# Causal masking in the stick-breaking attention of the second block: from a mask matmul on the scores to GpSimd selects on the softplus terms and the weights

A Trainium2 kernel in raw Bass, reviewed for correctness before it was run.

## The reference

~~~python
import jax, jax.numpy as jnp
from jax import lax
import numpy as np
import math
D_MODEL = 1024
BATCH = 1
SEQ = 512
DEPTH = 1
CTX_LEN = 256
GRID_W = 64
RET_W = D_MODEL // 2
RET_HEADS = 4
RET_HEAD_DIM = RET_W // RET_HEADS
FOURIER_W = D_MODEL - RET_W
FOURIER_GROUPS = 4
FOURIER_GROUP_DIM = FOURIER_W // FOURIER_GROUPS
MIX_W = RET_W + FOURIER_W
IN_W = 4 * RET_W + FOURIER_W
D_FF = ((8 * D_MODEL // 3 + 127) // 128) * 128
CONV_WIDTH = 3
CHUNK = 128
ROPE_BASE = 10000.0
NORM_EPS = 1e-6
N_MOD = 6
def rms_norm(x, g):
    xf = x.astype(jnp.float32)
    xf = xf * lax.rsqrt(jnp.mean(xf * xf, axis=-1, keepdims=True) + NORM_EPS)
    return xf.astype(x.dtype) * g
def modulate(h, shift, scale):
    return h * (1 + scale) + shift
def adaln(cond, w, b):
    return jnp.split(jax.nn.silu(cond) @ w + b, N_MOD, axis=-1)
def split_heads(t):
    bsz, length, _ = t.shape
    return t.reshape(bsz, length, RET_HEADS, RET_HEAD_DIM).transpose(0, 2, 1, 3).astype(jnp.float32)
def axial_rope(length):
    t = jnp.arange(length)
    row = (t // GRID_W).astype(jnp.float32)
    col = (t % GRID_W).astype(jnp.float32)
    n_freq = RET_HEAD_DIM // 4
    freqs = ROPE_BASE ** (-jnp.arange(n_freq, dtype=jnp.float32) / n_freq)
    ang = jnp.concatenate([row[:, None] * freqs, col[:, None] * freqs], axis=-1)
    return jnp.cos(ang), jnp.sin(ang)
def apply_rope(t, cos, sin):
    half = RET_HEAD_DIM // 2
    t1, t2 = t[..., :half], t[..., half:]
    return jnp.concatenate([t1 * cos - t2 * sin, t1 * sin + t2 * cos], axis=-1)
def retention_scan(q, k, v, log_gamma, init_state, strict):
    bsz, heads, length, dk = q.shape
    dv = v.shape[-1]
    n_chunks = length // CHUNK
    pos = jnp.arange(CHUNK, dtype=jnp.float32)
    diff = pos[:, None] - pos[None, :]
    mask = diff > 0 if strict else diff >= 0
    dmask = jnp.where(mask[None], jnp.exp(jnp.where(mask, diff, 0.0)[None] * log_gamma[:, None, None]), 0.0)
    qc = q.reshape(bsz, heads, n_chunks, CHUNK, dk)
    kc = k.reshape(bsz, heads, n_chunks, CHUNK, dk)
    vc = v.reshape(bsz, heads, n_chunks, CHUNK, dv)
    scores = jnp.einsum('bhncd,bhnmd->bhncm', qc, kc) * dmask[:, None]
    intra = jnp.einsum('bhncm,bhnme->bhnce', scores, vc)
    zeta = jnp.exp((CHUNK - 1 - pos)[None, :] * log_gamma[:, None])
    xi = jnp.exp((pos + 1)[None, :] * log_gamma[:, None])
    kv = jnp.einsum('bhnmd,bhnme->nbhde', kc * zeta[None, :, None, :, None], vc)
    chunk_decay = jnp.exp(CHUNK * log_gamma)[None, :, None, None]
    def step(state, kv_i):
        return state * chunk_decay + kv_i, state
    _, prev = lax.scan(step, init_state, kv)
    cross = jnp.einsum('bhncd,nbhde->bhnce', qc * xi[None, :, None, :, None], prev)
    return (intra + cross).reshape(bsz, heads, length, dv)
def context_states(h_ctx, w_in, lg_f, lg_b):
    kv = h_ctx @ w_in[:, RET_W:3 * RET_W]
    k, v = jnp.split(kv, 2, axis=-1)
    k = split_heads(k) * RET_HEAD_DIM ** -0.5
    v = split_heads(v)
    length = k.shape[2]
    m = jnp.arange(length, dtype=jnp.float32)
    w_f = jnp.exp((length - 1 - m)[None, :] * lg_f[:, None])
    w_b = jnp.exp(m[None, :] * lg_b[:, None])
    s_f = jnp.einsum('bhld,hl,bhle->bhde', k, w_f, v)
    s_b = jnp.einsum('bhld,hl,bhle->bhde', k, w_b, v)
    return s_f, s_b
def fourier_mix(f):
    bsz, length, _ = f.shape
    fg = f.reshape(bsz, length, FOURIER_GROUPS, FOURIER_GROUP_DIM).astype(jnp.float32)
    out = jnp.fft.fft2(fg, axes=(1, 3), norm="ortho").real
    return out.reshape(bsz, length, FOURIER_W).astype(f.dtype)
def token_mixer(h, w_in, w_out, lg_f, lg_b, init_f, init_b, rope):
    proj = h @ w_in
    q, k, v, g, f = jnp.split(proj, [RET_W, 2 * RET_W, 3 * RET_W, 4 * RET_W], axis=-1)
    q = split_heads(q)
    k = split_heads(k) * RET_HEAD_DIM ** -0.5
    v = split_heads(v)
    if rope is not None:
        q = apply_rope(q, *rope)
        k = apply_rope(k, *rope)
    o_f = retention_scan(q, k, v, lg_f, init_f, strict=False)
    flip = lambda t: jnp.flip(t, axis=2)
    o_b = flip(retention_scan(flip(q), flip(k), flip(v), lg_b, init_b, strict=True))
    o = o_f + o_b
    o = o * lax.rsqrt(jnp.mean(o * o, axis=-1, keepdims=True) + NORM_EPS)
    bsz, length = h.shape[0], h.shape[1]
    o = o.transpose(0, 2, 1, 3).reshape(bsz, length, RET_W).astype(h.dtype)
    ret = o * jax.nn.silu(g)
    return jnp.concatenate([ret, fourier_mix(f)], axis=-1) @ w_out
def conv_ffn(h, w_up, conv_w, conv_b, w_down, rows):
    bsz, length, _ = h.shape
    u = (h @ w_up).reshape(bsz, rows, length // rows, 2 * D_FF)
    up = jnp.pad(u, ((0, 0), (0, 0), (1, 1), (0, 0)))
    u = up[:, :, :-2] * conv_w[0] + up[:, :, 1:-1] * conv_w[1] + up[:, :, 2:] * conv_w[2] + conv_b
    a, b = jnp.split(u.reshape(bsz, length, 2 * D_FF), 2, axis=-1)
    return (jax.nn.silu(a) * b) @ w_down
def first_inputs(seed: int = 0) -> dict:
    key = jax.random.key(seed)
    ks = jax.random.split(key, 20)
    nrm = lambda k, shape, s: jax.random.normal(k, shape, jnp.float32) * s
    base = 1.0 - 2.0 ** (-5.0 - jnp.arange(RET_HEADS, dtype=jnp.float32))
    logit = jnp.log(base / (1.0 - base))
    return {
        "x": nrm(ks[0], (BATCH, SEQ, D_MODEL), 1.0),
        "c": nrm(ks[1], (BATCH, D_MODEL), 1.0),
        "ctx": nrm(ks[2], (BATCH, CTX_LEN, D_MODEL), 1.0),
        "c_ctx": nrm(ks[3], (D_MODEL,), 1.0),
        "w_ada": nrm(ks[4], (DEPTH, D_MODEL, N_MOD * D_MODEL), D_MODEL ** -0.5),
        "b_ada": nrm(ks[5], (DEPTH, N_MOD * D_MODEL), 0.02),
        "g_mix_pre": 1.0 + nrm(ks[6], (DEPTH, D_MODEL), 0.05),
        "g_mix_post": 1.0 + nrm(ks[7], (DEPTH, D_MODEL), 0.05),
        "g_ffn_pre": 1.0 + nrm(ks[8], (DEPTH, D_MODEL), 0.05),
        "g_ffn_post": 1.0 + nrm(ks[9], (DEPTH, D_MODEL), 0.05),
        "w_in": nrm(ks[10], (DEPTH, D_MODEL, IN_W), D_MODEL ** -0.5),
        "ret_decay_fwd": logit[None] + nrm(ks[11], (DEPTH, RET_HEADS), 0.1),
        "ret_decay_bwd": logit[None] + nrm(ks[12], (DEPTH, RET_HEADS), 0.1),
        "w_out": nrm(ks[13], (DEPTH, MIX_W, D_MODEL), MIX_W ** -0.5),
        "w_up": nrm(ks[14], (DEPTH, D_MODEL, 2 * D_FF), D_MODEL ** -0.5),
        "conv_w": nrm(ks[15], (DEPTH, CONV_WIDTH, 2 * D_FF), CONV_WIDTH ** -0.5),
        "conv_b": nrm(ks[16], (DEPTH, 2 * D_FF), 0.02),
        "w_down": nrm(ks[17], (DEPTH, D_FF, D_MODEL), D_FF ** -0.5),
    }
def first_block(x, c, ctx, c_ctx, w_ada, b_ada, g_mix_pre, g_mix_post, g_ffn_pre, g_ffn_post,
              w_in, ret_decay_fwd, ret_decay_bwd, w_out, w_up, conv_w, conv_b, w_down):
    seq_len = x.shape[1]
    rows = seq_len // GRID_W
    rope = axial_rope(seq_len)
    ctx_s = ctx
    for layer in range(DEPTH):
        lg_f = jax.nn.log_sigmoid(ret_decay_fwd[layer].astype(jnp.float32))
        lg_b = jax.nn.log_sigmoid(ret_decay_bwd[layer].astype(jnp.float32))
        sh_a, sc_a, gt_a, sh_f, sc_f, gt_f = [m[:, None, :] for m in adaln(c, w_ada[layer], b_ada[layer])]
        csh_a, csc_a, cgt_a, csh_f, csc_f, cgt_f = adaln(c_ctx, w_ada[layer], b_ada[layer])
        h_ctx = modulate(rms_norm(ctx_s, g_mix_pre[layer]), csh_a, csc_a)
        s_f, s_b = context_states(h_ctx, w_in[layer], lg_f, lg_b)
        h_lat = modulate(rms_norm(x, g_mix_pre[layer]), sh_a, sc_a)
        mix = token_mixer(h_lat, w_in[layer], w_out[layer], lg_f, lg_b, s_f, s_b, rope)
        x = x + gt_a * rms_norm(mix, g_mix_post[layer])
        h_ffn = modulate(rms_norm(x, g_ffn_pre[layer]), sh_f, sc_f)
        ffn = conv_ffn(h_ffn, w_up[layer], conv_w[layer], conv_b[layer], w_down[layer], rows)
        x = x + gt_f * rms_norm(ffn, g_ffn_post[layer])
        if layer + 1 < DEPTH:
            zero = jnp.zeros_like(s_f)
            mix_c = token_mixer(h_ctx, w_in[layer], w_out[layer], lg_f, lg_b, zero, zero, None)
            ctx_s = ctx_s + cgt_a * rms_norm(mix_c, g_mix_post[layer])
            h_cffn = modulate(rms_norm(ctx_s, g_ffn_pre[layer]), csh_f, csc_f)
            ffn_c = conv_ffn(h_cffn, w_up[layer], conv_w[layer], conv_b[layer], w_down[layer], 1)
            ctx_s = ctx_s + cgt_f * rms_norm(ffn_c, g_ffn_post[layer])
    return x
CONV_WIDTH_2 = D_MODEL // 2
CONV_KERNEL = 31
N_HEADS = 8
HEAD_DIM = 64
ATT_WIDTH = N_HEADS * HEAD_DIM
N_BRANCH = 2
D_FF_2 = -(-8 * D_MODEL // (3 * 256)) * 256
IN_COLS = 2 * CONV_WIDTH_2 + 3 * ATT_WIDTH + N_BRANCH * D_MODEL
Q_BLOCK = 128
EPS = 1e-6
def rmsnorm(x, g):
    xf = x.astype(jnp.float32)
    y = xf * lax.rsqrt(jnp.mean(xf * xf, axis=-1, keepdims=True) + EPS)
    return (y * g.astype(jnp.float32)).astype(x.dtype)
def layernorm(x, g, b):
    xf = x.astype(jnp.float32)
    mu = jnp.mean(xf, axis=-1, keepdims=True)
    xc = xf - mu
    y = xc * lax.rsqrt(jnp.mean(xc * xc, axis=-1, keepdims=True) + EPS)
    return (y * g.astype(jnp.float32) + b.astype(jnp.float32)).astype(x.dtype)
def causal_depthwise_conv(u, w, b):
    ch = u.shape[-1]
    y = lax.conv_general_dilated(
        u, w[:, None, :].astype(u.dtype), window_strides=(1,), padding=[(CONV_KERNEL - 1, 0)],
        dimension_numbers=("NWC", "WIO", "NWC"), feature_group_count=ch)
    return y + b
def stick_breaking_attention(q, k, v):
    s_len = q.shape[1]
    scale = 1.0 / math.sqrt(q.shape[-1])
    qf = q.astype(jnp.float32) * scale
    kf = k.astype(jnp.float32)
    vf = v.astype(jnp.float32)
    outs = []
    for start in range(0, s_len, Q_BLOCK):
        end = start + Q_BLOCK
        z = jnp.einsum("bqhd,bkhd->bhqk", qf[:, start:end], kf[:, :end])
        t_idx = start + jnp.arange(Q_BLOCK)[:, None]
        s_idx = jnp.arange(end)[None, :]
        causal = s_idx < t_idx
        log_keep = jnp.where(causal, jax.nn.log_sigmoid(-z), 0.0)
        log_after = lax.cumsum(log_keep, axis=3, reverse=True) - log_keep
        a = jnp.where(causal, jnp.exp(jax.nn.log_sigmoid(z) + log_after), 0.0)
        outs.append(jnp.einsum("bhqk,bkhd->bqhd", a, vf[:, :end]))
    return jnp.concatenate(outs, axis=1).astype(q.dtype)
def hybrid_mixer(h, w_in, conv_w, conv_b, conv_ln_g, conv_ln_b, w_conv_out, w_att_out, w_o):
    b, s, _ = h.shape
    proj = h @ w_in
    glu_in, qkv, gates = jnp.split(proj, [2 * CONV_WIDTH_2, 2 * CONV_WIDTH_2 + 3 * ATT_WIDTH], axis=-1)
    u_val, u_gate = jnp.split(glu_in, 2, axis=-1)
    u = u_val * jax.nn.sigmoid(u_gate)
    u = causal_depthwise_conv(u, conv_w, conv_b)
    u = jax.nn.silu(layernorm(u, conv_ln_g, conv_ln_b))
    y_conv = u @ w_conv_out
    qkv = qkv.reshape(b, s, 3, N_HEADS, HEAD_DIM)
    o = stick_breaking_attention(qkv[:, :, 0], qkv[:, :, 1], qkv[:, :, 2])
    y_att = o.reshape(b, s, ATT_WIDTH) @ w_att_out
    g_conv, g_att = jnp.split(gates, 2, axis=-1)
    merged = jax.nn.sigmoid(g_conv) * y_conv + jax.nn.sigmoid(g_att) * y_att
    return merged @ w_o
def swiglu_ffn(h, w_ffn_in, w_ffn_out):
    gate, up = jnp.split(h @ w_ffn_in, 2, axis=-1)
    return (jax.nn.silu(gate) * up) @ w_ffn_out
def _normal(k, shape, scale):
    return jax.random.normal(k, shape, jnp.float32) * scale
def second_inputs(seed: int = 0) -> dict:
    key = jax.random.key(seed)
    ks = jax.random.split(key, 20)
    D = D_MODEL
    return {
        "x": _normal(ks[0], (BATCH, SEQ, D), 1.0),
        "c": _normal(ks[1], (BATCH, D), 1.0),
        "ada_w": _normal(ks[2], (DEPTH, D, 6 * D), D ** -0.5),
        "ada_b": _normal(ks[3], (DEPTH, 6 * D), 0.02),
        "pre_mix_g": 1.0 + _normal(ks[4], (DEPTH, D), 0.02),
        "post_mix_g": 1.0 + _normal(ks[5], (DEPTH, D), 0.02),
        "pre_ffn_g": 1.0 + _normal(ks[6], (DEPTH, D), 0.02),
        "post_ffn_g": 1.0 + _normal(ks[7], (DEPTH, D), 0.02),
        "w_in": _normal(ks[8], (DEPTH, D, IN_COLS), D ** -0.5),
        "conv_w": _normal(ks[9], (DEPTH, CONV_KERNEL, CONV_WIDTH_2), CONV_KERNEL ** -0.5),
        "conv_b": _normal(ks[10], (DEPTH, CONV_WIDTH_2), 0.02),
        "conv_ln_g": 1.0 + _normal(ks[11], (DEPTH, CONV_WIDTH_2), 0.02),
        "conv_ln_b": _normal(ks[12], (DEPTH, CONV_WIDTH_2), 0.02),
        "w_conv_out": _normal(ks[13], (DEPTH, CONV_WIDTH_2, D), CONV_WIDTH_2 ** -0.5),
        "w_att_out": _normal(ks[14], (DEPTH, ATT_WIDTH, D), ATT_WIDTH ** -0.5),
        "w_o": _normal(ks[15], (DEPTH, D, D), D ** -0.5),
        "w_ffn_in": _normal(ks[16], (DEPTH, D, 2 * D_FF_2), D ** -0.5),
        "w_ffn_out": _normal(ks[17], (DEPTH, D_FF_2, D), D_FF_2 ** -0.5),
    }
def second_block(x, c, ada_w, ada_b, pre_mix_g, post_mix_g, pre_ffn_g, post_ffn_g, w_in, conv_w, conv_b,
              conv_ln_g, conv_ln_b, w_conv_out, w_att_out, w_o, w_ffn_in, w_ffn_out):
    c_act = jax.nn.silu(c)
    for l in range(DEPTH):
        mod = c_act @ ada_w[l] + ada_b[l]
        sh1, sc1, ga1, sh2, sc2, ga2 = [m[:, None, :] for m in jnp.split(mod, 6, axis=-1)]
        h = rmsnorm(x, pre_mix_g[l]) * (1.0 + sc1) + sh1
        y = hybrid_mixer(h, w_in[l], conv_w[l], conv_b[l], conv_ln_g[l], conv_ln_b[l],
                         w_conv_out[l], w_att_out[l], w_o[l])
        x = x + ga1 * rmsnorm(y, post_mix_g[l])
        h = rmsnorm(x, pre_ffn_g[l]) * (1.0 + sc2) + sh2
        y = swiglu_ffn(h, w_ffn_in[l], w_ffn_out[l])
        x = x + ga2 * rmsnorm(y, post_ffn_g[l])
    return x
def setup_inputs(seed=0):
    out = dict(first_inputs(seed))
    for name, value in second_inputs(seed + 1).items():
        if name != "x":
            out[name + "_2"] = value
    return out
def reference(
    x, c, ctx, c_ctx, w_ada, b_ada, g_mix_pre, g_mix_post, g_ffn_pre, g_ffn_post, w_in,
    ret_decay_fwd, ret_decay_bwd, w_out, w_up, conv_w, conv_b, w_down, c_2, ada_w_2, ada_b_2,
    pre_mix_g_2, post_mix_g_2, pre_ffn_g_2, post_ffn_g_2, w_in_2, conv_w_2, conv_b_2,
    conv_ln_g_2, conv_ln_b_2, w_conv_out_2, w_att_out_2, w_o_2, w_ffn_in_2, w_ffn_out_2,
):
    x = first_block(
        x, c, ctx, c_ctx, w_ada, b_ada, g_mix_pre, g_mix_post, g_ffn_pre, g_ffn_post, w_in,
        ret_decay_fwd, ret_decay_bwd, w_out, w_up, conv_w, conv_b, w_down,
    )
    return second_block(
        x, c_2, ada_w_2, ada_b_2, pre_mix_g_2, post_mix_g_2, pre_ffn_g_2, post_ffn_g_2, w_in_2,
        conv_w_2, conv_b_2, conv_ln_g_2, conv_ln_b_2, w_conv_out_2, w_att_out_2, w_o_2,
        w_ffn_in_2, w_ffn_out_2,
    )
_drawn_inputs = setup_inputs
def setup_inputs(seed=0):
    import zlib
    import numpy as np
    out = dict(_drawn_inputs(seed))
    spreads = {}
    factors = {'conv_b': 5.012,
     'pre_mix_g_2': 5.974,
     'post_mix_g_2': 6.766,
     'pre_ffn_g_2': 16.84,
     'post_ffn_g_2': 29.122,
     'conv_b_2': 8.0,
     'conv_ln_g_2': 29.369,
     'conv_ln_b_2': 28.141}
    for name, (base, spread) in spreads.items():
        noise = np.random.default_rng([zlib.crc32(name.encode()), seed]).standard_normal(out[name].shape)
        drawn = base * np.exp(spread * noise) if base else spread * noise
        out[name] = __import__('jax').numpy.asarray(drawn.astype(out[name].dtype))
    for name, factor in factors.items():
        out[name] = (out[name] * factor).astype(out[name].dtype)
    return out
~~~

## The kernel before

This version passed the check below.

Parts that the change does not touch are left out, as marked.

~~~python
from contextlib import ExitStack
import numpy as np
import concourse.bass as bass
from concourse import mybir
P = 128
D, L, LC = 1024, 512, 256
KT = D // P
TT, TC = L // P, LC // P
HEADS, HD = 4, 128
RET = HEADS * HD
GROUPS = 4
FF = ((8 * D // 3 + 127) // 128) * 128
FT = FF // P
ROW = 64
NH2, HD2 = 8, 64
CW = 512
CT = CW // P
TAPS = 31
EPS = 1e-6
CH = 2048
NEG = -1e30
C_Q, C_KV, C_F, C_DFT, C_G = 0, 2, 6, 9, (8, 10)
C_OUT = 11
C_UP = 15
C_DOWN = C_UP + FT
C_U = C_DOWN + 12
C_K2, C_V2, C_Q2, C_GATES = C_U + 4, C_U + 6, C_U + 8, C_U + 10
C_MERGE = C_GATES + 8
C_O = C_MERGE + 4
C_UP2 = C_O + 4
C_DOWN2 = C_UP2 + FT
N_CHUNKS = C_DOWN2 + FT // 2
ADA_FIRST = 8
ADA_W = 1024
ADA_GROUPS = 10
STEPS_UP = 24
STEPS_DOWN = STEPS_UP + FT + 12
STEPS = KT * ADA_GROUPS
VECS = [("c", KT), ("cc", KT), ("c2", KT), ("b_ada", 48), ("b_ada2", 48), ("g0", KT), ("p0", KT), ("g1", KT),
        ("p1", KT), ("g2", KT), ("p2", KT), ("g3", KT), ("p3", KT), ("cw", 3 * 2 * FT), ("cb", 2 * FT),
        ("cw2", TAPS * CT), ("cb2", CT), ("lng", CT), ("lnb", CT), ("dec", 2 * HEADS), ("mpos", 2 * TC)]
VAT = {}
# ... lines 43 to 46 left out
NV = _at
B_OUT, B_UP = 0, KT
B_DOWN = B_UP + 2 * FT
B_U = B_DOWN + KT
B_K2, B_V2, B_Q2, B_MERGE = B_U + 8, B_U + 12, B_U + 16, B_U + 20
B_O = B_MERGE + 16
B_UP2 = B_O + KT
B_DOWN2 = B_UP2 + 2 * FT
SHIFT_AT, SCALE_AT, GATE_AT = {1: 8, 2: 32, 3: 56}, {1: 16, 2: 40, 3: 64}, {0: 0, 1: 24, 2: 48, 3: 72}
PAIRS = 2 * NH2
SP_W = 11 * P
GATE_ORDER = (*range(12), "mean", 12, 13, "var", 14, 15)
HALVES = tuple(1 if j in (-1, 5, 10, 16) else 2 for j in range(-1, PAIRS + 1))
TAPS_AT = (2, 7, 4, 10, 5, 5, 7, 8, 5, 5, 7, 6)
GATE_HI_AT, GATE_LO_AT = (-1, 1, 4, 6, 8, 10, 12, 14), (0, 2, 5, 7, 9, 11, 13, 15)
SLOTS = 3
Y_BANKS = {0: (0, 1, 2, 3), 1: (2, 3, 0, 1), 2: (0, 1, 2, 3), 3: (2, 3, 0, 1)}
U_BANKS = (0, 2, 4, 2)
BAND = L + (TT - 1) * P
HALF, FOLD = L // 2, L // 2 + 2
DFT_W = 4 * FOLD
MIX_ORDER = (4, 0, 5, 1, 6, 7, 2, 3)
def build(nc, weights, ada, ada_later, x_t, ctx_t, vecs, rope, band, pos, csd, masks, sel, x_rows, gain_row, out):
    F, R = mybir.dt.float32, mybir.dt.float32r
    ALU, ACT = mybir.AluOpType, mybir.ActivationFunctionType
    mult, add, sub = ALU.mult, ALU.add, ALU.subtract
    stack = ExitStack()
    with stack:
        KB = 1024
        base = [(nc.sbuf_base + 31) // 32 * 32]
        def fix(name, shape, dt=F):
            size = int(np.prod(shape[1:])) * 4
            t = nc.alloc_sbuf_tensor_at(name, shape, dt, offset=base[0])
            base[0] += (size + 31) // 32 * 32
            return t
        def over(name, shape, at, dt=F):
            return nc.alloc_sbuf_tensor_at(name, shape, dt, offset=int(at))
        vec = fix("vec", [P, NV])
        ones = fix("ones", [P, P])
        csil = fix("csil", [P, KT])
        csil2 = fix("csil2", [P, KT])
        rstd = fix("rstd", [P, L])
        scratch = fix("scratch", [P, 2, L])
        ACC_AT = base[0]
# ... lines 91 to 104 left out
        zeta = fix("zeta", [P, 2, HEADS, TC])
        base[0] = (base[0] + 1023) // 1024 * 1024
        xT = fix("xT", [P, KT, L])
        H0 = base[0]
        hH, hL = fix("hH", [P, KT, L], R), fix("hL", [P, KT, L], R)
        W_AT = base[0]
        raw, WH = fix("raw", [P, SLOTS, CH]), fix("WH", [P, SLOTS, CH], R)
        WL = over("WL", [P, SLOTS, CH], W_AT, R)
        HALF_AT = base[0]
        ada_half = fix("ada_half", [P, 2, ADA_W])
        U = base[0]
# ... lines 116 to 138 left out
        decay = (over("decay0", [P, BAND], U + 96 * KB), over("decay1", [P, BAND], U + 56 * KB))
        xsq = over("xsq", [P, KT, L], H0 + 16 * KB)
        xi = over("xi", [P, 2, L], U + 59.5 * KB)
        aF = over("aF", [P, 4, L], U + 63.5 * KB)
        comb = over("comb", [P, L], U + 75.5 * KB)
        oT = over("oT", [P, HEADS, L], U + 77.5 * KB)
        fH, fL = over("fH", [P, GROUPS, L], U, R), over("fL", [P, GROUPS, L], U + 8 * KB, R)
        fcH, fcL = over("fcH", [P, 2, L], U + 16 * KB, R), over("fcL", [P, 2, L], U + 20 * KB, R)
        fold, mixF = over("fold", [P, 2, 2, HALF], U + 24 * KB), over("mixF", [P, 2, L], U + 28 * KB)
        alt, cosT = over("alt", [P, HALF + 1], U + 64 * KB), over("cosT", [P, HALF + 1], U + 65.5 * KB)
        upper = over("upper", [P, 2, HALF], U + 68 * KB)
        middle = over("middle", [P, GROUPS], U + 67 * KB)
        mixH, mixL = over("mixH", [P, KT, L], U + 32 * KB, R), over("mixL", [P, KT, L], U + 48 * KB, R)
        GH, GL = over("GH", [P, FT, L], U, R), over("GL", [P, FT, L], U + 44 * KB, R)
        tmp1 = over("tmp1", [P, 4, L], U)
        tA, tB = over("tA", [P, 2, L], U + 88 * KB), over("tB", [P, 2, L], U + 92 * KB)
        yT = over("yT", [P, KT, L], H0)
        uT, cacc = over("uT", [P, CT, L], U), over("cacc", [P, CT, L], U + 8 * KB)
        q2H, q2L = over("q2H", [P, 4, L], U + 16 * KB, R), over("q2L", [P, 4, L], U + 24 * KB, R)
        k2H, k2L = over("k2H", [P, 4, L], U + 32 * KB, R), over("k2L", [P, 4, L], U + 40 * KB, R)
        v2F = over("v2F", [P, TT, CW], U + 48 * KB)
        maskR = over("maskR", [P, 4, P], U + 56 * KB, R)
        gates, gates_k = over("gates", [P, 10, L], U + 58 * KB), over("gates_k", [P, 2, 4, L], U + 32 * KB)
        spH = over("spH", [P, 2, SP_W], U + 78 * KB, R)
        spL = over("spL", [P, 2, SP_W], U + 89 * KB, R)
        mgH, mgL = over("mgH", [P, KT, L], H0 + 16 * KB, R), over("mgL", [P, KT, L], U + 78 * KB, R)
        atF = over("atF", [P, 2, L], HALF_AT)
        sptmp, spF = scratch, over("spF", [P, 2, L], ACC_AT)
        xB, gpB = over("xB", [P, 4, L], HALF_AT), over("gpB", [P, D], ACC_AT)
        x_tok, y_tok = over("x_tok", [P, TT, D], H0), over("y_tok", [P, TT, D], H0 + 16 * KB)
        mask_in = over("mask_in", [P, 4, P], U + 16 * KB)
        lnsq = over("lnsq", [P, CT, L], U)
        cH, cL = over("cH", [P, CT, L], U, R), over("cL", [P, CT, L], U + 8 * KB, R)
        odd_sq, last_xy, sums = [], [], []
        for m, at in enumerate((U + 88 * KB, U + 88 * KB, U + 16 * KB, U + 88 * KB)):
            odd_sq.append(over(f"odd_sq{m}", [P, 2, L], at))
            last_xy.append(over(f"last_xy{m}", [P, L], at + 4 * KB))
            sums.append(over(f"sums{m}", [P, 3, L], at + 6 * KB))
        assert U + 101.5 * KB <= nc.sbuf_usable_end, (U, nc.sbuf_usable_end)
        bank = [stack.enter_context(nc.psum_tensor(f"bank{i}", [P, 512], F)) for i in range(8)]
        sems = {}
        class Sems:
            def __getattr__(self, name):
                if name not in sems:
                    sems[name] = stack.enter_context(nc.semaphore(name))
                return sems[name]
        s = Sems()
        x_in = [stack.enter_context(nc.semaphore(f"x{i}_in")) for i in range(4)]
        adaf_in = [stack.enter_context(nc.semaphore(f"adaf{i}_in")) for i in range(ADA_FIRST)]
        raw_in = [stack.enter_context(nc.semaphore(f"raw{i}_in")) for i in range(SLOTS)]
        ada_in = [stack.enter_context(nc.semaphore(f"ada_half{i}_in")) for i in range(2)]
        def v(name, i, n=1):
            return vec[:, VAT[name] + i:VAT[name] + i + n]
        def step(n, of):
            return 1 if n < of - 1 else 17 - of
        def done(c, n, of):
            return 16 * c + (n + 1 if n < of - 1 else 16)
        def gate_buf(i):
            return gates[:, i, :] if i < 10 else gates_k[:, i % 2, (i - 10) // 2, :]
        def sp_at(p):
            a, x = divmod(p, 4)
            return P * ((a % 2, 2, 4, 7)[x])
        def gate_done(i):
            return done(C_GATES + i // 2, i % 2, 2)
        def mix_at(tile):
            return MIX_ORDER.index(tile) + 1
        def transformed(eng, g):
            if g < GROUPS - 1:
                eng.wait_ge(s.dft_done, g + 1)
            else:
                eng.wait_ge(s.mm_done, 16 * C_DFT + 16)
        block = stack.enter_context(nc.Block())
        class Chain:
            def __init__(self, eng, sem):
                self.eng, self.sem, self.n = eng, sem, 0
            def mark(self, ins):
                self.n += 1
                ins.then_inc(self.sem, 1)
                return self.n
            def need(self, n):
                self.eng.wait_ge(self.sem, n)
# ... lines 220 to 222 left out
        def _(sp):
            sp.dma_start(vec[:, :], vecs).then_inc(s.vec_in, 16)
            for i in range(4):
                ks = slice(2 * i, 2 * i + 2)
                sp.dma_start(xT[:, ks, :], x_t[:, ks, :]).then_inc(x_in[i], 16)
            for i in range(ADA_FIRST):
                sp.dma_start(adaf[:, i, :], ada[i]).then_inc(adaf_in[i], 16)
# ... lines 230 to 241 left out
            for c in range(3, C_U + 5):
                load_chunk(c)
            sp.dma_start(mask_in[:, :, :], masks).then_inc(s.mask_in, 16)
            for c in range(C_U + 5, N_CHUNKS):
                load_chunk(c)
            for i in range(2 * TT):
                sp.wait_ge(s.x_new, 3 * KT + i + 1)
                at = slice(CW * (i % 2), CW * (i % 2) + CW)
                sp.dma_start(out[P * (i // 2):P * (i // 2) + P, at], x_tok[:, i // 2, at]).then_inc(s.out_done, 16)
            sp.wait_ge(s.out_done, 16 * 2 * TT)
        @block.gpsimd
        def _(pool):
            pool.dma_start(selT[:, :], sel).then_inc(s.sel_in, 16)
            nc.gpsimd.memset(csil_pair[:, :, :], 0.0).then_inc(s.const_set, 1)
            nc.gpsimd.memset(eps[:, :], EPS).then_inc(s.const_set, 1)
            nc.gpsimd.memset(ones[:, :], 1.0).then_inc(s.const_set, 1)
            nc.gpsimd.memset(lift[:, :], 0.0).then_inc(s.const_set, 1)
            nc.gpsimd.memset(gp3[:, :], 0.0).then_inc(s.const_set, 1)
            pool.wait_ge(s.const_set, 5)
            for q in range(4):
                nc.gpsimd.memset(lift[32 * q:32 * q + 1, q:q + 1], 1.0).then_inc(s.const_set, 1)
            pool.wait_ge(s.mod0_sum, ADA_FIRST)
            for a in range(STEPS):
                if a >= 2:
                    pool.wait_ge(s.ada_read, a - 1)
                pool.dma_start(ada_half[:, a % 2, :], ada_later[a]).then_inc(ada_in[a % 2], 16)
            pool.wait_ge(s.turned, 1)
            for q in range(4):
                pool.dma_start(gain_row.rearrange("(k q j) -> q k j", q=4, j=32)[q], gpT[32 * q:32 * q + KT, :])\
                    .then_inc(s.rows_out, 16)
            pool.wait_ge(s.rows_out, 64)
            pool.dma_start(gpB[:, :], gain_row.partition_broadcast(P)).then_inc(s.rows_in, 16)
            for k in range(KT):
                pool.wait_ge(s.turned, k + 2)
                blocks = xB[:, k % 4, :].rearrange("p (b j) -> p b j", j=32)
                for q in range(4):
                    at = slice(P * k + 32 * q, P * k + 32 * q + 32)
                    pool.dma_start(x_rows[:, at].rearrange("(b i) j -> i b j", i=32), blocks[32 * q:32 * q + 32, :, :])\
                        .then_inc(s.rows_out, 16)
                pool.wait_ge(s.rows_out, 64 * (k + 2))
            pool.wait_ge(s.mm_done, 16 * C_DOWN2)
            pool.dma_start(x_tok[:, :, :], x_rows.rearrange("(t p) c -> p t c", p=P)).then_inc(s.rows_in, 16)
        @block.scalar
        def _(act):
            A = nc.scalar.activation
            own = Chain(act, s.act_own)
            def split_hi(c, width=CH):
                slot = c % SLOTS
# ... lines 290 to 537 left out
            for i in range(4):
# ... lines 539 to 545 left out
                A(scratch[:, i % 2, :], bank[U_BANKS[i] + 1][:, :], ACT.Sigmoid).then_inc(s.u_sig, 1)
            act.wait_ge(s.mask_in, 16)
            A(maskR[:, :, :], mask_in[:, :, :], ACT.Copy).then_inc(s.mask_ready, 1)
            for c0, ready in ((C_K2, s.k2_hi), (C_V2, None), (C_Q2, s.q2_hi)):
                for i in range(4):
# ... lines 551 to 559 left out
                        A(q2H[:, i, :], bank[i][:, :], ACT.Copy, scale=HD2 ** -0.5).then_inc(ready, 1)
            pin_ln_exp()
            def gate_copy(i):
                act.wait_ge(s.mm_done, gate_done(i))
                A(gate_buf(i), bank[6 + GATE_ORDER.index(i) % 2][:, :], ACT.Copy).then_inc(s.gate_out, 1)
            def softplus(p):
                w = P * (p % 4 + 1)
                for e in range(2):
                    act.wait_ge(s.z_done, 2 * p + e + 1)
                    if p:
                        act.wait_ge(s.sp_sum, 2 * p + e - 1)
                    A(sptmp[:, e, 0:w], bank[2 * (p % 2) + e][:, 0:w], ACT.Abs).then_inc(s.sp_step, 1)
                for e in range(2):
                    act.wait_ge(s.sp_step, 4 * p + e + 1)
                    A(sptmp[:, e, 0:w], sptmp[:, e, 0:w], ACT.Exp, scale=-1.0).then_inc(s.sp_step, 1)
                for e in range(2):
                    act.wait_ge(s.sp_step, 4 * p + e + 3)
                    A(sptmp[:, e, 0:w], sptmp[:, e, 0:w], ACT.Ln, bias=1.0).then_inc(s.sp_ln, 1)
            def softplus_hi(p):
                w, at = P * (p % 4 + 1), sp_at(p)
                for e in range(2):
                    act.wait_ge(s.sp_sum, 2 * p + e + 1)
                    if p % 4 and p > 4:
                        act.wait_ge(s.arg_done, 8 * (p // 4))
                    A(spH[:, e, at:at + w], spF[:, e, 0:w], ACT.Copy).then_inc(s.sp_hi, 1)
            def weigh(p):
                w = P * (p % 4 + 1)
                for e in range(2):
                    act.wait_ge(s.arg_done, 2 * p + e + 1)
                    if p:
                        act.wait_ge(s.pv2_done, 2 * p + e - 1)
                    A(atF[:, e, 0:w], bank[2 * (p % 2) + e][:, 0:w], ACT.Exp).then_inc(s.at_exp, 1)
            for j in range(-1, PAIRS):
                if j + 1 < PAIRS:
                    softplus(j + 1)
                if 7 <= j <= 10:
                    gate_copy(j - 1)
                if j == 13:
                    for k in range(CT):
                        act.wait_ge(s.ln_center, k + 1)
                        A(lnsq[:, k, :], cacc[:, k, :], ACT.Square).then_inc(s.lnsq_ready, 1)
                if j == PAIRS - 1:
                    split_hi(C_MERGE + 1)
                if 0 <= j <= 5:
# ... lines 604 to 606 left out
                if j >= 0:
                    weigh(j)
                if j + 1 < PAIRS:
                    softplus_hi(j + 1)
                if j == 14:
# ... lines 612 to 663 left out
        def _(dve):
            V = nc.vector
            TT_, TS, STT = V.tensor_tensor, V.tensor_scalar, V.scalar_tensor_tensor
# ... lines 667 to 679 left out
            def ada_step():
# ... lines 681 to 686 left out
                if k == 0:
                    TS(ada_acc[:, :], w, c_col, None, mult).then_inc(s.ada_read, 1)
                    return
                if k == 1 and group:
                    dve.wait_ge(s.ada_read, a)
# ... lines 692 to 696 left out
                if k < KT - 1:
                    ins.then_inc(s.ada_read, 1)
                    return
                own.link(ins)
                own.link(V.transpose(w, ada_acc[:, :]))
# ... lines 702 to 1097 left out
            def softplus_sum(p):
                w = P * (p % 4 + 1)
                for e in range(2):
# ... lines 1101 to 1103 left out
                    STT(spF[:, e, 0:w], bank[2 * (p % 2) + e][:, 0:w], 0.0, sptmp[:, e, 0:w], ALU.max, add)\
                        .then_inc(s.sp_sum, 1)
            def softplus_lo(p):
                w, at = P * (p % 4 + 1), sp_at(p)
                for e in range(2):
                    dve.wait_ge(s.sp_hi, 2 * p + e + 1)
                    TT_(spL[:, e, at:at + w], spF[:, e, 0:w], spH[:, e, at:at + w], sub).then_inc(s.sp_lo, 1)
            def head_pair(a):
                dve.wait_ge(s.pv2_done, 8 * a + 8)
# ... lines 1113 to 1209 left out
        def _(pe):
            mm = nc.tensor.matmul
            def mm3(o, lh, ll, rh, rl, start, stop, skip=False):
                mm(o, lh, rh, start=start, stop=False, skip_group_check=skip)
                mm(o, lh, rl, start=False, stop=False, skip_group_check=skip)
# ... lines 1215 to 1217 left out
            def wblock(c, k, a, b):
                slot = c % SLOTS
                return WH[:, slot, 256 * k + a:256 * k + b], WL[:, slot, 256 * k + a:256 * k + b]
            def project(o, c, n, src_h, src_l, ks, start=True, stop=True, ready=None):
                for x, (kb, k) in enumerate(ks):
                    if ready is not None:
# ... lines 1224 to 1226 left out
                return ins
            def project_pair(c, src_h, src_l, ks, ready, of):
                for x, (kb, k) in enumerate(ks):
                    pe.wait_ge(ready[0], ready[1] + x + 1)
# ... lines 1231 to 1235 left out
            ALL = [(k, k) for k in range(KT)]
# ... lines 1237 to 1244 left out
            pe.wait_ge(s.pair_ready, 2)
            def token_sums(b, src, start, stop, by=ones[:, 0:32]):
                for q in range(4):
                    ins = mm(bank[b][32 * q:32 * q + 32, 0:P], by, src[:, P * q:P * q + P], start=start,
# ... lines 1249 to 1281 left out
            for c in range(KT + 4):
                if c < ADA_FIRST:
# ... lines 1284 to 1286 left out
                    for k in range(KT):
                        q = 32 * (k % 4)
                        ins = mm(bank[6 + c % 2][q:q + 32, 0:256], csil_pair[:, k, :], adaf[:, c, 256 * k:256 * k + 256],
                                 start=(k < 4), stop=(k >= 4), skip_group_check=True)
                    ins.then_inc(s.mod0_sum, 1)
                if c == 4:
# ... lines 1293 to 1309 left out
                if c == KT + 3:
                    pe.wait_ge(s.sq_used, KT - 1)
                    pe.wait_ge(s.sxx_ready, 1)
                    mm(bank[4][:, 0:LC], ones[:, :], csqacc[:, :], start=True, stop=True).then_inc(s.stat_done, 1)
            for p in range(2):
                slot, c = 0, C_KV + 2 * p
# ... lines 1316 to 1361 left out
            def o_stat(h):
                pe.wait_ge(s.osq_ready, h + 1)
                if h:
                    pe.wait_ge(s.oroot_ready, h)
                mm(bank[1][:, :], ones[:, :], scratch[:, 1, :], start=True, stop=True).then_inc(s.ostat_done, 1)
            pe.wait_ge(s.kc_lo, 4)
            for i in range(TT * HEADS + 2):
                if i < TT * HEADS:
# ... lines 1370 to 1372 left out
                    if i >= 2:
                        pe.wait_ge(s.a_mul, i - 1)
                    ks = slice(P * j, P * j + P)
                    mm3(bank[4 + i % 2][:, :], kH[:, h, ks], kL[:, h, ks], qH[:, h, :], qL[:, h, :], True, True)\
                        .then_inc(s.s_done, 1)
                if i == 1:
# ... lines 1379 to 1382 left out
                if i >= 2:
# ... lines 1384 to 1387 left out
                    hs = slice(P * h, P * h + P)
                    mm(bank[6 if h % 2 == 0 else 0][:, :], vF[:, j, hs], aF[:, (i - 2) % 4, :], start=(j == 0),
                       stop=(j == TT - 1)).then_inc(s.pv_done, 1)
                if i == 2 or TT <= i < TT * HEADS and i % TT == 0:
# ... lines 1392 to 1467 left out
            def early_stats(m):
                pe.wait_ge(s.sq_added, 6 * m + 6)
                token_sums(4, sums[m][:, 0, :], True, False)
                token_sums(5, sums[m][:, 1, :], True, False)
                pe.wait_ge(s.xy_added, 6 * m + 6)
                token_sums(6, sums[m][:, 2, :], True, False)
            def keep_running(m, times):
                c, still = ((C_UP, mixH[:, 7, :]), (C_U, GH[:, 10, :]), (C_UP2, q2L[:, 3, :]))[m]
                for _ in range(times):
                    mm(bank[7][:, :], wblock(c, 0, 0, P)[0], still, start=True, stop=True)
            def late_stats(m):
                have((C_UP, C_U, C_UP2)[m])
                pe.wait_ge(s.mod_read, (2, 5, 6)[m])
                keep_running(m, 2)
                pe.wait_ge(s.yy_ready, (m + 1) * KT)
                token_sums(4, odd_sq[m][:, 0, :], False, True).then_inc(s.ystat_done, 1)
                pe.wait_ge(s.gp_squared, m + 1)
                token_sums(5, odd_sq[m][:, 0, :], False, True, gp_last[:, 0:1].to_broadcast([P, 32]))\
                    .then_inc(s.zstat_done, 1)
                keep_running(m, 2)
                pe.wait_ge(s.xy_ready, (m + 1) * KT)
                token_sums(6, last_xy[m][:, :], False, True).then_inc(s.xystat_done, 1)
                pe.wait_ge(s.const_set, 9)
                pe.wait_ge(s.root_ready, m + 1)
# ... lines 1492 to 1496 left out
            def lead(c, banks, at):
                have(c + 1)
                for k in range(KT):
                    pe.wait_ge(s.h_hi, at + k + 1)
                    for j in range(2):
                        for x in range(2):
                            wh, wl = wblock(c + j, k, P * x, P * x + P)
                            o = bank[banks[j] + x][:, :]
                            mm(o, wh, hH[:, k, :], start=(k == 0), stop=False)
                            mm(o, wl, hH[:, k, :], start=False, stop=False)
                    pe.wait_ge(s.h_lo, at + k + 1)
                    for j in range(2):
                        for x in range(2):
                            wh, wl = wblock(c + j, k, P * x, P * x + P)
                            ins = mm(bank[banks[j] + x][:, :], wh, hL[:, k, :], start=False, stop=(k == KT - 1))
                            if k == KT - 1:
                                ins.then_inc(s.mm_done, step(x, 2))
# ... lines 1514 to 1526 left out
            def out_phase(m, c0, free0, src_h, src_l, ready, order=ALL):
                for p in range(4):
                    have(c0 + p)
                    for n in range(2):
# ... lines 1531 to 1537 left out
                        if t == KT - 1:
                            project(bank[3][:, :], c0 + p, n, src_h, src_l, order[:-1], True, False)
                            early_stats(m)
                            project(bank[3][:, :], c0 + p, n, src_h, src_l, order[-1:], False, True)\
                                .then_inc(s.mm_done, step(n, 2))
                        elif p:
# ... lines 1544 to 1547 left out
            def down_phase(m, c0, free0, tiles_before):
                for p in range(4):
                    for j in range(3):
                        c = c0 + 3 * p + j
                        have(c)
                        ks = [(k, 8 * j + k) for k in range(min(8, FT - 8 * j))]
                        for n in range(2):
                            t = 2 * p + n
# ... lines 1556 to 1559 left out
                            if last:
                                project(o, c, n, GH, GL, ks[:-1], False, False)
                                early_stats(m)
                            ins = project(o, c, n, GH, GL, ks[-1:] if last else ks, j == 0, j == 2,
                                          ready=(s.ffn_lo, tiles_before + 8 * j) if p == 0 and n == 0 else None)
                            if j == 2:
# ... lines 1566 to 1613 left out
            def gate_free(q):
                if q == 1:
                    pe.wait_ge(s.mod_read, 6)
                if q < 2:
                    return
                last = GATE_ORDER[q - 2]
                if last == "mean":
# ... lines 1621 to 1626 left out
            def gate_half():
# ... lines 1628 to 1635 left out
                              part == 0, part == 1)
                if part:
                    ins.then_inc(s.mm_done, step(i % 2, 2))
                    if i in (11, 13):
                        gate_free(q + 1)
                        pe.wait_ge(s.ln_part, 3 if i == 11 else 6)
                        mm(bank[6 + (q + 1) % 2][:, :], ones[:, :], lnsq[:, 0, :], start=True, stop=True)\
                            .then_inc(s.lnstat_done, 1)
            def scores(p):
                a, x = divmod(p, 4)
                j, w = 3 - x, P * (x + 1)
                if p == 0:
                    pe.wait_ge(s.bank_free, B_Q2 + 2)
                elif p == 1:
                    pe.wait_ge(s.bank_free, B_MERGE)
                else:
                    pe.wait_ge(s.at_exp, 2 * p - 2)
                ks, qs = slice(P * j, P * j + P), slice(P * j, L)
                for n, (kx, qx) in enumerate(((k2H, q2H), (k2H, q2L), (k2L, q2H))):
                    for e in range(2):
                        r = slice(64 * e, 64 * e + 64)
                        mm(bank[2 * (p % 2) + e][:, 0:w], kx[r, a, ks], qx[r, a, qs], start=(n == 0), stop=False,
                           skip_group_check=True)
                for e in range(2):
                    mm(bank[2 * (p % 2) + e][:, 0:P], maskR[:, 0, :], maskR[:, 1, :], start=False, stop=True,
                       skip_group_check=True).then_inc(s.z_done, 1)
            def arguments(p):
                x = p % 4
                for e in range(2):
                    pe.wait_ge(s.sp_lo, 2 * p + e + 1)
                    for y in range(x + 1):
                        at, wy = sp_at(p - x + y), P * (y + 1)
                        o = bank[2 * (p % 2) + e][:, P * (x - y):P * (x + 1)]
                        lhs = maskR[:, 2 if y == x else 3, :]
                        mm(o, lhs, spH[:, e, at:at + wy], start=False, stop=False, skip_group_check=True)
                        ins = mm(o, lhs, spL[:, e, at:at + wy], start=False, stop=(y == x), skip_group_check=True)
                    ins.then_inc(s.arg_done, 1)
            def values(p):
                a, x = divmod(p, 4)
                w = P * (x + 1)
                for e in range(2):
                    pe.wait_ge(s.at_exp, 2 * p + e + 1)
                    if x == 0 and a >= 2:
                        pe.wait_ge(s.o2_lo, a - 1)
                    r = slice(64 * e, 64 * e + 64)
                    mm(bank[4 + a % 2][r, L - w:L], v2F[:, 3 - x, P * a + 64 * e:P * a + 64 * e + 64], atF[:, e, 0:w],
                       start=(x == 0), stop=(x == 3), skip_group_check=True).then_inc(s.pv2_done, 1)
            for j in range(-1, PAIRS + 1):
                if j == -1:
                    gate_half()
                    pe.wait_ge(s.mask_ready, 1)
                if j >= 1:
                    values(j - 1)
                if j + 1 < PAIRS:
                    scores(j + 1)
                if j >= 0:
                    gate_half()
                if 0 <= j < PAIRS:
                    arguments(j)
                    if HALVES[j + 1] == 2:
                        gate_half()
            pe.wait_ge(s.at_exp, 4 * NH2)
            for p in range(4):
                have(C_MERGE + p)
# ... lines 1700 to 1717 left out
            def rows(q, t, half, first, last):
                at = slice(P * t, P * t + P)
                o = bank[2 * t + half][:, :]
                for kk in range(2):
# ... lines 1722 to 1724 left out
                    ins = mm3(o, GH[:, k, at], GL[:, k, at], wh, wl, first and kk == 0, last and kk == 1)
                return ins
            Q = FT // 2
            for q in range(Q - 2):
                have(C_DOWN2 + q)
                pe.wait_ge(s.ffn_lo, FT + 2 * q + 2)
                for t in (3, 1, 2, 0):
                    if q == 0 and t < 3:
                        pe.wait_ge(s.bank_free, B_UP2 + 2 * (FT, FT - 2, FT - 1)[t])
                    for half in range(2):
                        ins = rows(q, t, half, q == 0, False)
                ins.then_inc(s.mm_done, 16)
            have(C_DOWN2 + Q - 1)
            pe.wait_ge(s.ffn_lo, 2 * FT)
            for t in range(TT):
                for half in range(2):
                    rows(Q - 2, t, half, False, False)
                    rows(Q - 1, t, half, False, True).then_inc(s.y_done, 1)
def tiles(w, cols):
    k = w.shape[0] // P
    return np.concatenate([w[:, c].reshape(k, P, -1) for c in cols], axis=2).transpose(1, 0, 2)
def col(i, width=P):
    return slice(i * width, (i + 1) * width)
def weight_stream(w_in, w_out, w_up, w_down, w_in2, w_conv, w_att, w_o, w_ffn_in, w_ffn_out, dft):
    out = np.zeros((N_CHUNKS, P, CH), np.float32)
# ... lines 1750 to 1776 left out
        out[C_V2 + p] = tiles(w_in2[CW * p:CW * p + CW], [col(4, CW)]).reshape(P, CH)
    for p in range(8):
        put(C_GATES + p, w_in2, [col(10 + p, 256)])
    return out
def tables():
    f32 = np.float32
    n_freq = HD // 4
    freqs = (f32(10000.0) ** (-np.arange(n_freq, dtype=f32) / f32(n_freq))).astype(f32)
    t = np.arange(L)
    ang = np.concatenate([(t // ROW).astype(f32)[:, None] * freqs, (t % ROW).astype(f32)[:, None] * freqs], 1)
    cos, sin = np.cos(ang).T, np.sin(ang).T
    rope = np.stack([np.concatenate([cos, cos]), np.concatenate([-sin, sin])], 1).astype(f32)
    band = (np.arange(BAND)[None, :] - np.arange(P)[:, None] - (TT - 1) * P).astype(f32)
    pos = np.broadcast_to(np.arange(1, L + 1, dtype=f32), (P, L)).copy()
    e = np.outer(np.arange(P), np.arange(P)) % P * (2 * np.pi / P)
    csd = (np.concatenate([np.cos(e), np.sin(e)], 1) / 256.0).astype(f32)
    a = np.outer(np.arange(HALF), np.arange(FOLD)) % L * (2 * np.pi / L)
    waves = np.stack([np.cos(a), -np.sin(a)], 1).reshape(2, P, 2 * FOLD).transpose(1, 0, 2).reshape(P, DFT_W)
    signs = np.broadcast_to(1.0 - 2.0 * (np.arange(HALF + 1) % 2), (P, HALF + 1))
    dft = np.concatenate([waves, signs], axis=1).astype(f32)
    key, query = np.arange(P)[:, None], np.arange(P)[None, :]
    masks = np.stack([np.eye(P), np.where(key >= query, NEG, 0.0), np.where(key >= query, -1.0, 0.0),
                      -np.ones((P, P))], 1).astype(f32)
    return rope, band, pos, csd, dft, masks
def kernel(x, c, ctx, c_ctx, w_ada, b_ada, g_mix_pre, g_mix_post, g_ffn_pre, g_ffn_post, w_in,
           ret_decay_fwd, ret_decay_bwd, w_out, w_up, conv_w, conv_b, w_down, c_2, ada_w_2, ada_b_2,
           pre_mix_g_2, post_mix_g_2, pre_ffn_g_2, post_ffn_g_2, w_in_2, conv_w_2, conv_b_2,
           conv_ln_g_2, conv_ln_b_2, w_conv_out_2, w_att_out_2, w_o_2, w_ffn_in_2, w_ffn_out_2):
    import concourse.bacc as bacc
    from concourse.bass_utils import run_bass_kernel_spmd
    def vt(a):
        return np.asarray(a).reshape(-1, P).T
    def feature_major(a, n):
        return np.ascontiguousarray(np.asarray(a).reshape(n, KT, P).transpose(2, 1, 0))
    rope, band, pos, csd, dft, masks = tables()
    decays = np.concatenate([np.asarray(ret_decay_fwd)[0], np.asarray(ret_decay_bwd)[0]])
    m = np.arange(LC, dtype=np.float32).reshape(TC, P).T
    vecs = np.concatenate(
        [vt(c), vt(c_ctx), vt(c_2), vt(b_ada), vt(ada_b_2), vt(g_mix_pre), vt(g_mix_post), vt(g_ffn_pre),
         vt(g_ffn_post), vt(pre_mix_g_2), vt(post_mix_g_2), vt(pre_ffn_g_2), vt(post_ffn_g_2), vt(conv_w),
         vt(conv_b), vt(conv_w_2), vt(conv_b_2), vt(conv_ln_g_2), vt(conv_ln_b_2),
         np.broadcast_to(decays, (P, 2 * HEADS)), LC - 1 - m, m], axis=1)
    stream = weight_stream(*(np.asarray(w)[0] for w in (w_in, w_out, w_up, w_down, w_in_2, w_conv_out_2,
                                                        w_att_out_2, w_o_2, w_ffn_in_2, w_ffn_out_2)), dft)
    ada = np.stack([tiles(np.asarray(w_ada)[0], [col(i), col(KT + i)]).reshape(P, CH) for i in range(ADA_FIRST)])
    later = np.concatenate([np.asarray(w_ada)[0][:, 2 * D:], np.asarray(ada_w_2)[0]], axis=1)
    ada_later = later.reshape(KT, P, ADA_GROUPS, ADA_W).transpose(2, 0, 1, 3).reshape(STEPS, P, ADA_W)
    arrays = {"weights": stream, "ada": ada, "ada_later": ada_later, "x_t": feature_major(x, L), "ctx_t": feature_major(ctx, LC),
              "vecs": vecs, "rope": rope, "band": band, "pos": pos, "csd": csd, "masks": masks,
              "sel": np.tile(np.eye(32, dtype=np.float32), (4, 1))}
    arrays = {k: np.ascontiguousarray(a) for k, a in arrays.items()}
    nc = bacc.Bacc("TRN2", target_bir_lowering=False, num_devices=1, dynamic_dma_scratch_size=1024)
    args = {k: nc.dram_tensor(k, a.shape, mybir.dt.float32, kind="ExternalInput").ap() for k, a in arrays.items()}
    out = nc.dram_tensor("out_t", (L, D), mybir.dt.float32, kind="ExternalOutput").ap()
    x_rows = nc.dram_tensor("x_rows", (L, D), mybir.dt.float32, kind="Internal").ap()
    gain_row = nc.dram_tensor("gain_row", (D,), mybir.dt.float32, kind="Internal").ap()
    build(nc, x_rows=x_rows, gain_row=gain_row, out=out, **args)
    r = run_bass_kernel_spmd(nc, [arrays], core_ids=[0])
    return r.results[0]["out_t"].reshape(1, L, D)
~~~

## The change

The change removes the fourth matmul of each score tile, which added -1e30 above the causal limit through an identity and a mask tile. GpSimd, idle in this phase, now applies the limit with `affine_select`: it zeroes the diagonal block of `spF` after the softplus sum, and the diagonal block of `atF` after the exponential. ScalarE and TensorE wait on the new semaphores `sp_cut` and `at_cut`. The mask tensor shrinks from four tiles to the two that the cumulative sums still need.

~~~diff
--- before.py
+++ after.py
@@ -17,9 +17,8 @@
 CT = CW // P
 TAPS = 31
 EPS = 1e-6
 CH = 2048
-NEG = -1e30
 C_Q, C_KV, C_F, C_DFT, C_G = 0, 2, 6, 9, (8, 10)
 C_OUT = 11
 C_UP = 15
 C_DOWN = C_UP + FT
@@ -156,18 +155,18 @@
         uT, cacc = over("uT", [P, CT, L], U), over("cacc", [P, CT, L], U + 8 * KB)
         q2H, q2L = over("q2H", [P, 4, L], U + 16 * KB, R), over("q2L", [P, 4, L], U + 24 * KB, R)
         k2H, k2L = over("k2H", [P, 4, L], U + 32 * KB, R), over("k2L", [P, 4, L], U + 40 * KB, R)
         v2F = over("v2F", [P, TT, CW], U + 48 * KB)
-        maskR = over("maskR", [P, 4, P], U + 56 * KB, R)
+        maskR = over("maskR", [P, 2, P], U + 56 * KB, R)
         gates, gates_k = over("gates", [P, 10, L], U + 58 * KB), over("gates_k", [P, 2, 4, L], U + 32 * KB)
         spH = over("spH", [P, 2, SP_W], U + 78 * KB, R)
         spL = over("spL", [P, 2, SP_W], U + 89 * KB, R)
         mgH, mgL = over("mgH", [P, KT, L], H0 + 16 * KB, R), over("mgL", [P, KT, L], U + 78 * KB, R)
         atF = over("atF", [P, 2, L], HALF_AT)
         sptmp, spF = scratch, over("spF", [P, 2, L], ACC_AT)
         xB, gpB = over("xB", [P, 4, L], HALF_AT), over("gpB", [P, D], ACC_AT)
         x_tok, y_tok = over("x_tok", [P, TT, D], H0), over("y_tok", [P, TT, D], H0 + 16 * KB)
-        mask_in = over("mask_in", [P, 4, P], U + 16 * KB)
+        mask_in = over("mask_in", [P, 2, P], U + 16 * KB)
         lnsq = over("lnsq", [P, CT, L], U)
         cH, cL = over("cH", [P, CT, L], U, R), over("cL", [P, CT, L], U + 8 * KB, R)
         odd_sq, last_xy, sums = [], [], []
         for m, at in enumerate((U + 88 * KB, U + 88 * KB, U + 16 * KB, U + 88 * KB)):
@@ -264,8 +263,23 @@
             for a in range(STEPS):
                 if a >= 2:
                     pool.wait_ge(s.ada_read, a - 1)
                 pool.dma_start(ada_half[:, a % 2, :], ada_later[a]).then_inc(ada_in[a % 2], 16)
+            def causal(tile):
+                return nc.gpsimd.affine_select(tile, tile, [[1, P]], ALU.is_gt, 0.0, base=0, channel_multiplier=-1)
+            def limit_weights(p):
+                for e in range(2):
+                    pool.wait_ge(s.at_exp, 2 * p + e + 1)
+                    causal(atF[:, e, 0:P]).then_inc(s.at_cut, 1)
+            def limit_softplus(p):
+                for e in range(2):
+                    pool.wait_ge(s.sp_sum, 2 * p + e + 1)
+                    causal(spF[:, e, 0:P]).then_inc(s.sp_cut, 1)
+            limit_softplus(0)
+            for p in range(PAIRS):
+                limit_weights(p)
+                if p + 1 < PAIRS:
+                    limit_softplus(p + 1)
             pool.wait_ge(s.turned, 1)
             for q in range(4):
                 pool.dma_start(gain_row.rearrange("(k q j) -> q k j", q=4, j=32)[q], gpT[32 * q:32 * q + KT, :])\
                     .then_inc(s.rows_out, 16)
@@ -577,9 +591,9 @@
                     A(sptmp[:, e, 0:w], sptmp[:, e, 0:w], ACT.Ln, bias=1.0).then_inc(s.sp_ln, 1)
             def softplus_hi(p):
                 w, at = P * (p % 4 + 1), sp_at(p)
                 for e in range(2):
-                    act.wait_ge(s.sp_sum, 2 * p + e + 1)
+                    act.wait_ge(s.sp_cut, 2 * p + e + 1)
                     if p % 4 and p > 4:
                         act.wait_ge(s.arg_done, 8 * (p // 4))
                     A(spH[:, e, at:at + w], spF[:, e, 0:w], ACT.Copy).then_inc(s.sp_hi, 1)
             def weigh(p):
@@ -1653,29 +1667,28 @@
                 ks, qs = slice(P * j, P * j + P), slice(P * j, L)
                 for n, (kx, qx) in enumerate(((k2H, q2H), (k2H, q2L), (k2L, q2H))):
                     for e in range(2):
                         r = slice(64 * e, 64 * e + 64)
-                        mm(bank[2 * (p % 2) + e][:, 0:w], kx[r, a, ks], qx[r, a, qs], start=(n == 0), stop=False,
-                           skip_group_check=True)
-                for e in range(2):
-                    mm(bank[2 * (p % 2) + e][:, 0:P], maskR[:, 0, :], maskR[:, 1, :], start=False, stop=True,
-                       skip_group_check=True).then_inc(s.z_done, 1)
+                        ins = mm(bank[2 * (p % 2) + e][:, 0:w], kx[r, a, ks], qx[r, a, qs], start=(n == 0),
+                                 stop=(n == 2), skip_group_check=True)
+                        if n == 2:
+                            ins.then_inc(s.z_done, 1)
             def arguments(p):
                 x = p % 4
                 for e in range(2):
                     pe.wait_ge(s.sp_lo, 2 * p + e + 1)
                     for y in range(x + 1):
                         at, wy = sp_at(p - x + y), P * (y + 1)
                         o = bank[2 * (p % 2) + e][:, P * (x - y):P * (x + 1)]
-                        lhs = maskR[:, 2 if y == x else 3, :]
+                        lhs = maskR[:, 0 if y == x else 1, :]
                         mm(o, lhs, spH[:, e, at:at + wy], start=False, stop=False, skip_group_check=True)
                         ins = mm(o, lhs, spL[:, e, at:at + wy], start=False, stop=(y == x), skip_group_check=True)
                     ins.then_inc(s.arg_done, 1)
             def values(p):
                 a, x = divmod(p, 4)
                 w = P * (x + 1)
                 for e in range(2):
-                    pe.wait_ge(s.at_exp, 2 * p + e + 1)
+                    pe.wait_ge(s.at_cut, 2 * p + e + 1)
                     if x == 0 and a >= 2:
                         pe.wait_ge(s.o2_lo, a - 1)
                     r = slice(64 * e, 64 * e + 64)
                     mm(bank[4 + a % 2][r, L - w:L], v2F[:, 3 - x, P * a + 64 * e:P * a + 64 * e + 64], atF[:, e, 0:w],
@@ -1794,10 +1807,9 @@
     waves = np.stack([np.cos(a), -np.sin(a)], 1).reshape(2, P, 2 * FOLD).transpose(1, 0, 2).reshape(P, DFT_W)
     signs = np.broadcast_to(1.0 - 2.0 * (np.arange(HALF + 1) % 2), (P, HALF + 1))
     dft = np.concatenate([waves, signs], axis=1).astype(f32)
     key, query = np.arange(P)[:, None], np.arange(P)[None, :]
-    masks = np.stack([np.eye(P), np.where(key >= query, NEG, 0.0), np.where(key >= query, -1.0, 0.0),
-                      -np.ones((P, P))], 1).astype(f32)
+    masks = np.stack([np.where(key >= query, -1.0, 0.0), -np.ones((P, P))], 1).astype(f32)
     return rope, band, pos, csd, dft, masks
 def kernel(x, c, ctx, c_ctx, w_ada, b_ada, g_mix_pre, g_mix_post, g_ffn_pre, g_ffn_post, w_in,
            ret_decay_fwd, ret_decay_bwd, w_out, w_up, conv_w, conv_b, w_down, c_2, ada_w_2, ada_b_2,
            pre_mix_g_2, post_mix_g_2, pre_ffn_g_2, post_ffn_g_2, w_in_2, conv_w_2, conv_b_2,
~~~

## The check

The check is the build for the chip, then a run in the instruction-level simulator with its race detector on. The run must end, and the outputs must be finite and agree with the reference within bounds. The ways it can end:

A. it passes
B. a data race: two accesses to the same memory (SBUF, PSUM or DRAM) that nothing orders, a PSUM bank conflict among them
C. a semaphore race: a wait that different increments can meet, or an increment or clear that is not ordered with a wait and can change what the wait sees
D. deadlock or hang: instructions wait on each other for ever, whether the build finds the cycle, the simulator stops, or the run times out
E. NaN or inf turns up in an output or on the way
F. wrong values: finite, but they differ from the reference by more than the check allows
G. a read of memory that was never written or still holds another tile's data, or an access out of bounds
H. the build refuses the kernel: no space, an operand or instruction that the hardware rules do not allow, or a check of the builder such as low-precision accumulation
I. the chip stops the program with an error

## The review, before the run

**Semaphore counts.** `sp_cut` and `at_cut` each rise twice per `p`, on Pool alone and in order of `e`. The waits `2 * p + e + 1` in `softplus_hi` and `values` match that exactly. `z_done` still rises twice per `p`, now from the `n == 2` score matmuls, with `e=0` before `e=1`. Pool's waits on `sp_sum` and `at_exp` use the same formula as the producers' counts. Safe.

**Order on `spF`.** DVE writes it (`sp_sum`), Pool cuts it (`sp_cut`), ACT copies it (`sp_hi`), and DVE subtracts (`sp_lo`). The subtraction needs the uncorrupted `spF`, so the next softplus sum must already follow it on DVE. Pool's write is therefore ordered transitively. The slices of the two `e` are disjoint.

**Order on `atF`.** ACT writes, Pool cuts, PE reads. `weigh(p)` waits `pv2_done >= 2p+e-1`, which is `values(p-1)` for that `e`. That implies Pool's cut of the previous trip is done.

**Overlays.** `atF` lies on `ada_half[:, 0, :]`, and `gpB` lies on `spF`. Pool issues all 80 ada loads before its first cut. Both overlays were already needed before the change, so the ada steps must end before attention. The `gpB` load still waits `turned`, and now also sits behind the loop on Pool.

**Deadlock.** Pool runs `limit_softplus(0)`, then `limit_weights(p)` and `limit_softplus(p+1)`. ACT runs `softplus(j+1)`, `weigh(j)`, `softplus_hi(j+1)`. The cut that `softplus_hi(j+1)` needs lies behind `at_exp` of `weigh(j)`, which is earlier on ACT. PE needs `at_cut(j)` only in trip `j+1`, after `arguments(j)`. No cycle.

**PSUM.** The first score matmul starts over `0:w`, and the arguments accumulate with `start=False` on set bits. The stop flag has no effect of its own, as the Trainium skill's "PSUM — Partial Sum Buffer" page states. ACT may read bank `e=0` while PE writes `e=1`, but these are different banks. Pool touches only SBUF.

**Select and shapes.** The pattern `[[1, P]]` with `channel_multiplier=-1` gives query minus key. `is_gt` keeps key < query, which matches the reference's `s_idx < t_idx`. `masks` is [P, 2, P], matching `mask_in` and `maskR`. The indices 0 and 1 are the triangle and the full -1 tile.

**Numerics, the place that deserves the least trust.** At a masked position of the diagonal block the score used to be about -1e30, so `weigh` gave 0. Now the raw score stays in the bank. In `arguments`, columns `0:P` receive only the `y == x` term, which sums `sp` over keys at or after this one. For a masked key (key >= query), all of those `sp` were just zeroed. The argument is therefore the raw z, with no softplus subtracted, and `A(atF[:, e, 0:w], ..., ACT.Exp)` computes exp(z) before Pool's cut.

Size of z: `pre_mix_g_2` is multiplied by 5.974. The modulation `1 + sc1` has spread near 0.6, so h has rms about 5.97 × sqrt(1.36), roughly 7. With `w_in` at D^-0.5, q and k have spread near 7. Over 64 dimensions, scaled by 1/8, z has spread near 49.

fp32 exp overflows at 88.7, about 1.8 sigma, which is some 3.5 % of entries. There are 8 heads × 4 blocks × 8256, about 264,000 masked positions, so thousands become inf in `atF`. Permitted positions are safe, because z minus its inclusive softplus sum is at most about zero.

The select replaces the infs rather than multiplying them, so the final values could still be right. The inf nevertheless stands in an ACT result, on the way. The version passes only if the simulator tolerates that intermediate. Clamping the argument, or keeping the negative mask on the scores, would avoid it.

Chances: A 23 %, B 4 %, C 1 %, D 2 %, E 62 %, F 3 %, G 1 %, H 3 %, I 1 %.

Forecast: E

## The result

The version produced NaN or inf.

~~~text
NonfiniteError: dt.float32@bank0_set:[[512, 128], [1, 128]]_acted has 317 nonfinite elements, 1.934814453125%
~~~

## Why

**The fault.** The change removes the matmul that added the mask tile holding -1e30 to the scores. It moves the causal limit to two GpSimd selects, one before and one after the exponential. In between, the masked half of each diagonal block holds raw scores, and ScalarE takes their exponential.

**Before.** A masked score was about -1e30. Its softplus, `max(z, 0) + ln(1 + exp(-|z|))`, was 0, and `weigh` turned the argument into 0.

**After.**
1. `scores` leaves z in columns `0:P` with no mask.
2. `softplus_sum` forms the softplus of z, and `causal(spF[:, e, 0:P])` replaces it by 0 wherever key >= query.
3. `arguments` adds, through `maskR[:, 0, :]`, minus the sum of `spF` over keys at or after the output key. Columns `0:P` receive only this `y == x` term. For a masked key every term of that sum belongs to a masked position of the same query, so the sum is 0 and the argument stays z.
4. `weigh` runs `A(atF[:, e, 0:w], bank[2 * (p % 2) + e][:, 0:w], ACT.Exp)`. fp32 exp overflows above about 88.7.
5. `causal(atF[:, e, 0:P])` would put 0 there, but it waits for `at_exp`, which comes after the exponential.

Permitted positions have z minus their own softplus and more, which is at most about zero, so they cannot overflow.

**The message.** It names an activation on `bank0` over 128 partitions and 128 columns. Among the lines shown, `softplus` and `weigh` read that shape, and `Abs` of a finite score is finite, so it is the `Exp`. Bank 0 with width 128 means e = 0 and p = 0, 4, 8 or 12. The first in code order is p = 0, in trip j = 0 of ScalarE's loop; the message does not give p.

317 of 128 × 128 = 16384 is the printed 1.9348 %. The masked half with the diagonal has 128 × 129 / 2 = 8256 positions, and 317 of those is 3.84 %. A score spread near 49 puts about 3.5 % above 88.7, so the count fits.

**What plays no part.** The smaller `maskR` and `mask_in`, the new indices 0 and 1, the moved `stop` and `z_done`, and the waits on `sp_cut` and `at_cut` do not cause this. Cutting `spF` is needed for the permitted positions, whose sums would otherwise include masked keys. It is also what leaves the masked arguments uncompensated.

**Repair.** None is shown. The one best supported is to put back the mask matmul in `scores`, with its identity and `NEG` tiles and with `z_done` again on it: the earlier version has it so and passed the check. That cures the overflow, since the exponential again sees about -1e30. The two selects then become redundant. Keeping them beside the restored mask is not run.

A repair that keeps the matmul out is to take the minimum of the bank's columns `0:P` and 0.0 on VectorE after `arg_done`, with a semaphore that `weigh` waits on. Permitted arguments are at most about zero, so it would hardly change them, and masked ones would become at most 0, so their exponentials at most about 1 before the cut. It is not run.

**Not settled.** The positions of the 317 elements are not printed. Whether the final output would have been right is also open, because the run stopped at this activation.

## On a chip

Probably only the checker objects: `values` waits on `at_cut`, so TensorE reads `atF` only after the select has overwritten the masked block, whatever ScalarE wrote there. This rests on the code and on the select replacing values rather than multiplying them; nothing shown ran it on a chip.

## The review in hindsight

The review was right in both cause and letter. The deciding step was to follow one masked position through `arguments` instead of stopping at the correct final mask: "all of those `sp` were just zeroed. The argument is therefore the raw z". It saw that the second cut comes one instruction too late to protect the exponential.

It then put a size on z from the input factors, `'pre_mix_g_2': 5.974` above all, and reached a spread near 49 and "some 3.5 % of entries". The message gives 317 of 8256 masked positions, or 3.84 %, if all lie in the masked half as the argument requires.

It also kept apart two questions that are easily merged: whether the final values could be right, and whether an inf stands on the way. The check counts the second. No real flaw shows in the steps that led to the forecast.

## What to carry to other kernels

When a mask moves from before an exponential to after it, work out what the exponential now sees at the masked positions, using the real scale of the inputs. Zeroing one term of a difference can remove the very part that kept the argument below zero. A later overwrite may save the result, but a check for finite values on the way stops at the activation that produced the inf.
